# A change to a kernel

A Trainium2 kernel in raw Bass. Each change is traced through the code before it is run; then its result is given, and at the end why.

## The inputs

From the reference program:

~~~python
D_MODEL = 1024
BATCH = 1
SEQ = 512
DEPTH = 2
DEC_BATCH = 8
DEC_SEQ = 4
PAST_LEN = 256
PAGE_SIZE = 128
N_EVEN = (DEPTH + 1) // 2
N_ODD = DEPTH // 2
A_WIDTH = D_MODEL // 4
A_KERNEL = 3
DIL_GROUPS = ((128, 1), (512, 4), (2048, 16))
N_GROUPS_B = len(DIL_GROUPS)
HEADS_PER_GROUP = 4
HEAD_DIM = 64
B_QKV = N_GROUPS_B * HEADS_PER_GROUP * HEAD_DIM
B_OUT = HEADS_PER_GROUP * HEAD_DIM
IN_COLS = 3 * A_WIDTH + 3 * B_QKV
MIX_OUT = A_WIDTH + B_OUT
C_WIDTH = D_MODEL
C_KERNEL = 31
N_EXPERT_GROUPS = 4
EXPERTS_PER_GROUP = 8
N_EXPERTS = N_EXPERT_GROUPS * EXPERTS_PER_GROUP
TOP_K_IN_GROUP = 2
D_EXPERT = D_MODEL // 4
RMS_EPS = 1e-6
LN_EPS = 1e-5
NEG_INF = -1e30
kernel_name = "hybrid_shortconv_dilated_conformer_hmoe_step"
~~~

The reference program's inputs, by name, type and shape:

~~~text
x_prompt: float32 [1, 512, 1024]
x_sample: float32 [8, 4, 1024]
state_shortconv: float32 [1, 8, 2, 256]
cache_kv_w128: float32 [1, 8, 128, 2, 4, 64]
cache_kv_w512: float32 [1, 8, 256, 2, 4, 64]
cache_kv_w2048: float32 [1, 8, 256, 2, 4, 64]
state_conformer: float32 [1, 8, 30, 1024]
g_mix: float32 [2, 1024]
g_ffn: float32 [2, 1024]
g_final: float32 [1024]
w_in: float32 [1, 1024, 3072]
conv_a_w: float32 [1, 3, 256]
w_out: float32 [1, 512, 1024]
w_pw1: float32 [1, 1024, 2048]
b_pw1: float32 [1, 2048]
dw_w: float32 [1, 31, 1024]
dw_b: float32 [1, 1024]
ln_g: float32 [1, 1024]
ln_b: float32 [1, 1024]
w_pw2: float32 [1, 1024, 1024]
b_pw2: float32 [1, 1024]
w_router_group: float32 [2, 1024, 4]
b_router_group: float32 [2, 4]
w_router_expert: float32 [2, 1024, 32]
b_router_expert: float32 [2, 32]
w_gate: float32 [2, 32, 1024, 256]
w_up: float32 [2, 32, 1024, 256]
w_down: float32 [2, 32, 256, 1024]
~~~

## The kernel

This version passes the check below. Parts that the changes do not touch are left out, as marked.

~~~python
from contextlib import ExitStack
import concourse.bass as bass
import numpy as np
from concourse import mybir
F32 = mybir.dt.float32
BF16 = mybir.dt.bfloat16
I32 = mybir.dt.int32
ALU = mybir.AluOpType
ACT = mybir.ActivationFunctionType
AX = mybir.AxisListType
P = 128
D = 1024
KD = D // P
SEQ = 512
DEC_B, DEC_T = 8, 4
SAMPLES = DEC_B * DEC_T
TOK = SEQ + SAMPLES
TILES = 5
HALF = TOK // 2
ROWS = [P, P, P, P, SAMPLES]
GROUPS = 3
HD = 64
SCALE = HD ** -0.5
NEG = -1e30
EXPERTS = 32
EGROUPS = 4
# ... lines 27 to 36 stand in the diff
US = DEC_T + CK - 1
KEYS = [128, 256, 64]
KOFF = [0, 128, 384]
CACHED = 448
KV = 2 * CACHED + 4 * 256
C_ID, C_TRI, C_ONE, C_MEAN = 0, 128, 256, 384
C_SM = 512
C_SMALL = C_SM + CACHED + 3 * SAMPLES
# ... lines 45 to 51 stand in the diff
V_RB = V_DW + KD * CK
V_RW = V_RB + 72
V_END = V_RW + 2 * KD * 64
A_HT = 0
A_QK = A_HT + KD * TOK
A_V = A_QK + 12 * TOK
A_GB = A_V + TILES * 768
A_U = A_GB + 2 * TOK
A_YT = A_U + 2 * 514 + 2 * 48
# ... lines 61 to 74 left out
B_SIG = B_C + KD * TOK
B_WIN = B_SIG + 2 * TOK
B_STD = B_WIN + SAMPLES * CK
# ... lines 78 to 95 stand in the diff
    with ctx:
        def sb(name, shape, dt=F32):
# ... lines 98 to 104 stand in the diff
        cst = sb("cst", [P, C_END])
        sv = sb("sv", [P, V_END])
        ar = sb("ar", [P, ARENA])
        stat = sb("stat", [P, 3, 8])
        vec = sb("vec", [P, 64])
# ... lines 110 to 117 stand in the diff
            return a.rearrange(pat, **dims) if pat else a
        ident = cst[:, C_ID:C_ID + P]
        ones = cst[:, C_ONE:C_ONE + P]
        def bcast(ap, shape):
            return ap.to_broadcast(shape)
# ... lines 123 to 134 left out
        row_in = sem("row_in")
# ... lines 136 to 144 left out
        xn_ready = sem("xn_ready")
        turned = sem("turned")
# ... lines 147 to 194 left out
        class Moe:
            def __init__(self):
# ... lines 197 to 201 left out
                self.picks = sem("picks")
                self.ranks = sem("ranks")
# ... lines 204 to 217 stand in the diff
                self.at_done = sem("at_done")
                self.at_kept = sem("at_kept")
                self.down_done = sem("down_done")
                self.y_kept = sem("y_kept")
                self.y_out = [sem(f"y_out_{b}") for b in range(2)]
                self.gathered = [sem(f"gathered_{b}") for b in range(4)]
                self.all_out = sem("all_out")
# ... lines 225 to 231 stand in the diff
                self.at = sem(f"ex_at{n}")
                self.atk = sem(f"ex_atk{n}")
                self.down = sem(f"ex_down{n}")
                self.kept = sem(f"ex_kept{n}")
                self.out = sem(f"ex_out{n}")
                self.stored = sem(f"ex_stored{n}")
        moe, ex = Moe(), [Further(0), Further(1)]
# ... lines 239 to 252 left out
        cT = view(B_C, KD * TOK, "p (k t) -> p k t", k=KD)
        sigm = view(B_SIG, 2 * TOK, "p (h t) -> p h t", h=2)
        std = view(B_STD, TOK)
# ... lines 256 to 272 stand in the diff
            o = (A_XN0, M_XN, A_XN0, M_XN, M_HT)[call]
            return view(o, TILES * D, "p (i c) -> p i c", i=TILES)
        def wait_residual(eng, call, i=TILES - 1):
            if call == 0:
                eng.wait_ge(x_in_done, 16 * TILES)
            else:
                eng.wait_ge(x_updated, TILES * (call - 1) + i + 1)
# ... lines 280 to 284 left out
        def wait_conv(eng, k):
            eng.wait_ge(sconv_kept, k + 1)
            if k in PE_CONV:
                eng.wait_ge(pe_conv_kept, PE_CONV.index(k) + 1)
            else:
                eng.wait_ge(conv_done, k + 1 - sum(c < k for c in PE_CONV))
# ... lines 291 to 302 left out
        def _(sp):
            sp.dma_start(sv[:, :], smalls).then_inc(smalls_in, 16)
            sp.dma_start(cst[:, :], consts).then_inc(consts_in, 16)
            sp.dma_start(view(A_YT, 6 * P), masks).then_inc(masks_in, 16)
            sp.wait_ge(x_in_done, 16 * TILES)
            sp.dma_start(ring[:, 0, :], w_mix0[0]).then_inc(proj_w[0], 16)
            sp.dma_start(ring[:, 1, :], w_mix0[1]).then_inc(proj_w[1], 16)
            sp.dma_start(ring[:, 2, :], w_mix0[2]).then_inc(proj_w[2], 16)
            sp.wait_ge(zeros_out, 16 * 8)
            sp.dma_start(ring[:, 3, :], w_mix0[3]).then_inc(proj_w[3], 16)
            for c, m in enumerate((6, 12, 17)):
                n = KV * (3 if c < 2 else 2)
                sp.wait_ge(proj_done, m)
                sp.dma_start(ring[:, c, 0:n], kv_in[c, :, 0:n]).then_inc(kv_w[c], 16)
            sp.wait_ge(proj_done, 23)
            sp.dma_start(ring[:, 3, 0:4096], w_out).then_inc(wout_w, 16)
            def experts(n):
                for u in (2, 0, 1, 3) if n == 0 else (2, 3, 0, 1):
                    if n == 0:
                        if u < 3:
                            sp.wait_ge(so_done, 1)
                        else:
                            sp.wait_ge(wo_done, TILES)
                    elif u >= 2:
                        sp.wait_ge(z_done, 2 * KD)
                        sp.wait_ge(pe_conv_done, len(PE_CONV))
# ... lines 329 to 346 stand in the diff
                sp.dma_start(ring[:, c, 0:4096], w_pw1[c]).then_inc(pw1_w[c], 16)
            for c in range(2):
                sp.wait_ge(z_done, 4 * (c + 1))
                sp.dma_start(ring[:, c, 0:4096], w_pw2[c]).then_inc(pw2_w[c], 16)
            experts(1)
            for i in range(TILES):
                sp.wait_ge(y_ready, i + 1)
                sp.dma_start(y_out[P * i:P * i + ROWS[i], :], view(D * i, D, parts=ROWS[i])).then_inc(outs_done, 16)
            sp.wait_ge(outs_done, 16 * (TILES + 7))
        @block.gpsimd
        def _(pool):
            nc.gpsimd.memset(ring[:, 3, 0:D], 0.0).then_inc(zeros_made, 1)
            pool.wait_ge(zeros_made, 1)
            pool.wait_ge(proj_w[1], 16)
            for t in range(8):
                o = EXPERTS * JOB + P * t
                pool.dma_start(ys_dram[o:o + P, :], ring[:, 3, 0:D]).then_inc(zeros_out, 16)
# ... lines 364 to 367 left out
            nc.gpsimd.memset(ring[:, 2, R_QBD:R_QBD + 1536], 0.0).then_inc(pool_link, 1)
# ... lines 369 to 386 left out
            for n in range(16):
# ... lines 388 to 392 left out
                    pool.wait_ge(qz_ready, n)
                nc.gpsimd.tensor_copy(
# ... lines 395 to 431 stand in the diff
                    if q >= 4:
                        if k:
                            pool.wait_ge(x_updated, TILES * (2 * n + 1) + i - 1)
                        else:
# ... lines 436 to 442 stand in the diff
            pool.dma_start(cs[:, :, :, 0:CK - 1], st_c).then_inc(state_c_in, 16)
            for c in range(KD):
# ... lines 445 to 447 left out
                rows_ = cs[:, c, :, :]
# ... lines 449 to 454 left out
        def _(act):
            for i in range(TILES):
                act.dma_start(X[0:ROWS[i], i, :], x_in[P * i:P * i + ROWS[i], :]).then_inc(x_in_done, 16)
            links = [0]
            def link(ins):
                links[0] += 1
                ins.then_inc(act_link, 1)
                act.wait_ge(act_link, links[0])
            def norm(call):
                act.wait_ge(stats_set, 1)
                xn = xn_of(call)
                for i in range(TILES):
                    r = ROWS[i]
                    if call % 2 and i == TILES - 1:
                        act.wait_ge(pw2_done if call == 3 else wo_done, TILES)
# ... lines 470 to 475 left out
                    wait_residual(act, call, i)
                    link(nc.scalar.activation(xn[0:r, i, :], X[0:r, i, :], ACT.Square,
                                              accum_out=stat[0:r, 0, i:i + 1]))
                    nc.scalar.activation(stat[0:r, 1, i:i + 1], stat[0:r, 0, i:i + 1], ACT.Sqrt, scale=1.0 / D,
                                         bias=eps[0:r, 0:1]).then_inc(root_ready, 1)
                    if call < 4:
# ... lines 482 to 487 stand in the diff
                if 19 <= m <= 20:
                    continue
# ... lines 490 to 509 left out
                if m == 17:
# ... lines 511 to 513 left out
                    act.dma_start(v_out[SEQ:TOK, :], vS[0:SAMPLES, 4, :]).then_inc(outs_done, 16)
# ... lines 515 to 526 left out
            def exps(n):
# ... lines 528 to 533 left out
                nc.scalar.activation(sc, scores_of(n), ACT.Exp, bias=vec[:, 4 + n % 2:5 + n % 2],
                                     accum_out=vec[:, 6 + n % 2:7 + n % 2]).then_inc(exp_done, 1)
# ... lines 536 to 555 left out
            def experts(n):
                act.wait_ge(moe.routers, n + 1)
                nc.scalar.activation(view(M_R, TOK).rearrange("p (h t) -> p h t", h=2), psum[:, 0:2, 0:HALF],
                                     ACT.Copy).then_inc(moe.routers_kept, 1)
                act.wait_ge(moe.gshift, n + 1)
                g4 = view(M_R + 724, 20)
                nc.scalar.activation(g4, g4, ACT.Exp).then_inc(moe.gexp, 1)
# ... lines 563 to 576 stand in the diff
                        "a r c -> (a r) c")
                    for q in range(2):
# ... lines 579 to 598 stand in the diff
                                                     skip_runtime_bounds_check_because="at most MORE chunks")
# ... lines 600 to 615 stand in the diff
            act.wait_ge(outs_done, 16 * 5)
            norm(1)
            experts(0)
            norm(2)
            act.dma_start(brow, rows[0:1, :].to_broadcast([P, D])).then_inc(row_in, 16)
# ... lines 621 to 625 left out
            def keep_pe_conv(n):
                c = PE_CONV[n]
                act.wait_ge(pe_conv_done, n + 1)
                nc.scalar.activation(cT[:, c, 0:SEQ], psum[:, 6 + n, :], ACT.Identity,
                                     bias=sv[:, V_DWB + c:V_DWB + c + 1]).then_inc(pe_conv_kept, 1)
            for c in range(KD):
# ... lines 632 to 637 left out
                nc.scalar.activation(sigm[:, c % 2, :].rearrange("p (h t) -> p h t", h=2), psum[:, b:b + 2, 0:HALF],
                                     ACT.Sigmoid, bias=sv[:, V_BP1 + 8 + c:V_BP1 + 9 + c]).then_inc(sig_ready, 1)
# ... lines 640 to 668 left out
        def _(dve):
            links = [0]
            def link(ins):
                links[0] += 1
                ins.then_inc(dve_link, 1)
                dve.wait_ge(dve_link, links[0])
# ... lines 675 to 784 left out
            def combine(n):
                def update(i):
                    r = ROWS[i]
                    for k in range(2):
                        q = 2 * i + k
                        dve.wait_ge(moe.gathered[q % 4], 16 * ((3 if q % 4 < 2 else 2) * n + q // 4 + 1))
# ... lines 791 to 797 left out
            def experts(n):
                o = [M_R]
                def new(k, pat=None, **dims):
                    o[0] += k
                    return view(o[0] - k, k, pat, **dims)
                def const(c, k):
                    return cst[:, c:c + k]
                S5 = [P, TILES, EXPERTS]
# ... lines 806 to 809 left out
                em = new(160, "p (i e) -> p i e", i=TILES)
                tt = new(160, "p (i e) -> p i e", i=TILES)
                o1 = new(160, "p (i e) -> p i e", i=TILES)
                o2 = new(160, "p (i e) -> p i e", i=TILES)
                mk = new(160, "p (i e) -> p i e", i=TILES)
                rank = new(160, "p (i e) -> p i e", i=TILES)
# ... lines 816 to 829 stand in the diff
                    link(nc.vector.tensor_scalar(out, a, s1, s2, op0, op1))
                def red(out, a, op):
                    link(nc.vector.tensor_reduce(out, a, AX.X, op))
# ... lines 833 to 865 left out
                nc.vector.tensor_tensor(m2, m2, m1, ALU.subtract).then_inc(moe.eshift, 1)
# ... lines 867 to 875 left out
                for i in range(TILES):
                    tt_(base[:, i + 1, :], base[:, i, :], psum[:, 5, 32 * i:32 * i + 32], ALU.add)
                tt_(rank, psum[:, 6, 0:160].rearrange("p (i e) -> p i e", i=TILES), base[:, 0:TILES, :], ALU.add)
                cnt = base[:, TILES, :]
# ... lines 880 to 890 stand in the diff
                before(xb, extra, inc)
                ts_(d64, xb, 64.0, 64.0 * 31, ALU.mult, ALU.add)
                tt_(d64, d64, const(C_E64, 32), ALU.subtract)
                ts_(tt, rank, 64.0, None, ALU.is_ge)
                tt_(tt, tt, bcast(d64[:, None, :], S5), ALU.mult)
                tt_(tt, tt, bcast(const(C_E64, 32)[:, None, :], S5), ALU.add)
# ... lines 897 to 952 stand in the diff
            norm(2, combine(0))
            dve.wait_ge(xn_ready, 3 * TILES)
            dve.wait_ge(row_in, 16)
# ... lines 956 to 958 left out
            def glu(c):
# ... lines 960 to 971 left out
                nc.vector.scalar_tensor_tensor(
                    out=cs[:, c, :, CK - 1:US], in1=s[:, SEQ:TOK].rearrange("p (b t) -> p b t", b=DEC_B),
                    in0=psum[:, b + 1, SEQ - HALF:HALF].rearrange("p (b t) -> p b t", b=DEC_B),
                    scalar=ba, op0=ALU.add, op1=ALU.mult).then_inc(u_ready, 1)
# ... lines 976 to 1024 left out
        def _(pe):
            mm, tr = nc.tensor.matmul, nc.tensor.transpose
# ... lines 1027 to 1042 left out
            for m in range(23):
                b = 2 * (m % 3)
                chunk = 0 if m < 6 else 1 if m < 12 else 2 if m < 17 else 3
# ... lines 1046 to 1101 left out
            for bb in range(2):
                for s_, (rows_, g) in enumerate([(SAMPLES, g) for g in range(GROUPS)] + VT):
                    for q in range(4):
                        new = s_ < GROUPS
# ... lines 1106 to 1114 left out
            def scores(n):
# ... lines 1116 to 1124 left out
                at = 0
# ... lines 1126 to 1166 left out
            def project(call, src, blocks, weights, done):
# ... lines 1168 to 1187 left out
                pe.wait_ge(hT_ready, 10 * (call + 1))
# ... lines 1189 to 1193 left out
            def experts(n):
# ... lines 1195 to 1201 left out
                t.then_inc(moe.routers, 1)
                pe.wait_ge(moe.routers_kept, n + 1)
                for i in range(TILES):
                    r = ROWS[i]
                    t = mm(psum[0:r, 4, 36 * i:36 * i + 36], view(M_R + P * i, r), cst[:, C_SEL:C_SEL + 36],
                           start=True, stop=True)
                t.then_inc(moe.logits, 1)
                pe.wait_ge(moe.picks, n + 1)
# ... lines 1210 to 1250 stand in the diff
                            tr(psum[:, 7, 0:P], ave, ident).then_inc(ex[n].at, 1)
                            pe.wait_ge(ex[n].atk, before + c + 1)
                            for k in range(2):
# ... lines 1254 to 1287 stand in the diff
            pe.wait_ge(hT_ready, 30)
            hT2 = hT_of(2)
# ... lines 1290 to 1335 left out
def constants():
# ... lines 1337 to 1349 left out
    new = np.arange(32)
# ... lines 1351 to 1356 left out
    c[:, C_IOTAP:C_IOTAP + 32] = np.arange(32) + 100
    c[:, C_E64:C_E64 + 32] = 64 * np.arange(32)
    c[:, C_THR:C_THR + 8] = 64 * np.arange(1, 9)
    c[:, C_VALID:C_VALID + 5] = 1
# ... lines 1361 to 1366 stand in the diff
def prompt_masks():
    p = np.arange(P)
# ... lines 1369 to 1373 left out
    return np.concatenate([np.where(o, 0, NEG) for o in ok], 1).astype(np.float32)
# ... lines 1375 to 1377 left out
def kernel(**inputs):
# ... lines 1379 to 1406 left out
    moe = np.empty((2, EXPERTS, P, SLOT), np.float32)
# ... lines 1408 to 1441 left out
    prompt, new = kv[0:SEQ], kv[SEQ:].reshape(DEC_B, DEC_T, 2, 3, 4, HD)
# ... lines 1443 to 1449 left out
~~~

## The check

Each version is built for the chip and then run in the instruction-level simulator with its race detector on. The run must end, and the outputs must be finite and agree with the reference within bounds. A version can fail by a data race, a semaphore race, a deadlock, NaN or inf, wrong values, a read of memory that it has not written, or a refusal by the build. The simulator fills memory that was never written with NaN and refuses most reads of bytes that still belong to an earlier tile. The race detector takes semaphore waits and drains, with what follows from them, as order. Queue order serves between TensorE's matmuls and transposes, except in the row-tile case below; on another engine it does not order a compute instruction's write after an earlier compute instruction's read, whatever the distance. It also counts as data races, when nothing orders them, two engines on one PSUM bank and 32-partition quadrant, reads included; two matmuls from different row tiles of one tiling mode into one bank and quadrant; and two Pool instructions in which different Q7 cores both read or both write the same 16 partitions, the cores being counted from each operand's start partition. A wait on an engine's compute instruction covers its earlier compute instructions. Most reads of SBUF or PSUM bytes last written under another tensor's name are refused, padding included.

## Change 1, to the kernel above

~~~diff
--- before.py
+++ after.py
@@ -27,10 +27,10 @@
 FE = 256
 JOB = 64
 ASSIGNED = 2 * TOK
-XCOLS = ASSIGNED + JOB
 MORE = (ASSIGNED - 1) // JOB
 SLOT = 6144
 SLOTS = 4
+MSLOTS = SLOTS + 2
 CK = 31
 PE_CONV = (1, 4)
 UP = SEQ + CK - 1
@@ -45,7 +45,8 @@
 (C_IOTA, C_IOTAP, C_E64, C_THR, C_VALID, C_GI, C_GIP, C_SEL) = (
     C_SMALL, C_SMALL + 32, C_SMALL + 64, C_SMALL + 96, C_SMALL + 104, C_SMALL + 109, C_SMALL + 113,
     C_SMALL + 117)
-C_END = C_SEL + 36
+C_ROW, C_JOB, C_TOKEN = C_SEL + 36, C_SEL + 100, C_SEL + 148
+C_END = C_TOKEN + TILES
 V_GAIN = 0
 V_GPK = 32
 V_BP1, V_DWB, V_LNG, V_LNB, V_CA, V_DW = 48, 64, 72, 80, 88, 94
@@ -78,18 +79,21 @@
 B_ROW = B_STD + TOK
 M_XN = 0
 M_HT = TILES * D
-M_XS = 0
-M_STG = 9472
-M_XJ = M_STG + 2 * D
-M_SG = M_XJ + 2 * KD * JOB
+M_W = 0
+M_R = 2 * SLOT
+M_ROW = M_R + 2560
+M_JOB = M_ROW + 10 * JOB
+M_G = 2 * SLOT
+M_XT = M_G + D
+M_YG = M_G
+M_SG = M_XT + 3 * D
 M_ACT = M_SG + 2 * P
 M_AT = M_ACT + 2 * P
 M_Y = M_AT + 2 * P
-M_YG = M_Y + 2 * 512
-M_R = M_YG
-M_EX = M_YG
-M_GF = M_STG + D
-ARENA = max(B_ROW + D, A_YT + 4 * TOK, M_YG + 4 * D)
+M_EX = M_Y + 2 * 512
+M_EXT = M_EX + D
+M_GF = 2 * SLOT - D
+ARENA = max(B_ROW + D, A_YT + 4 * TOK, M_EXT + 512)
 def program(nc, x_in, w_mix0, kv_in, w_out, w_pw1, w_pw2, w_moe, smalls, consts, masks, rows, st_a, st_c,
             y_out, k_out, v_out, ua_p_out, ua_s_out, uc_p_out, uc_s_out):
     ctx = ExitStack()
@@ -98,7 +102,7 @@
             return ctx.enter_context(nc.sbuf_tensor(name, shape, dt))
         def sem(name):
             return ctx.enter_context(nc.semaphore(name))
-        xs_dram = nc.dram_tensor("rows_by_expert", (ASSIGNED, D), F32, kind="Internal").ap()
+        xn_dram = nc.dram_tensor("normed_rows", (TOK, D), F32, kind="Internal").ap()
         ys_dram = nc.dram_tensor("expert_outputs", ((EXPERTS + MORE) * JOB, D), F32, kind="Internal").ap()
         ring = sb("ring", [P, SLOTS, SLOT])
         X = sb("X", [P, TILES, D])
@@ -110,8 +114,12 @@
         mb = sb("mb", [P, P + 1280], BF16)
         eps = sb("eps", [P, 2])
         cw = sb("cw", [P, TILES, 2])
-        ix = sb("ix", [P, TILES, 4], I32)
-        jt = sb("jt", [1, 3 * EXPERTS], I32)
+        ix = sb("ix", [P, TILES, 2], I32)
+        tb = sb("tb", [P, 2 * MORE], I32)
+        rowi = sb("rowi", [P, 2 * TILES], I32)
+        ixg = sb("ixg", [P, 1], I32)
+        ixe = sb("ixe", [P, 1], I32)
+        jt = sb("jt", [1, 2 * EXPERTS], I32)
         psum = ctx.enter_context(nc.psum_tensor("psum", [P, 8, 512], F32))
         def view(off, n, pat=None, parts=P, **dims):
             a = ar[0:parts, off:off + n]
@@ -204,14 +212,17 @@
                 self.routers = sem("routers")
                 self.routers_kept = sem("routers_kept")
                 self.places = sem("places")
+                self.table = sem("table")
+                self.tokens = sem("tokens")
                 self.jobs = sem("jobs")
-                self.scattered = sem("scattered")
-                self.staged = [sem(f"staged_{b}") for b in range(6)]
-                self.st_turned = sem("st_turned")
-                self.xs_kept = sem("xs_kept")
-                self.xs_tail = sem("xs_tail")
-                self.w_in = [sem(f"w_in_{u}") for u in range(SLOTS)]
-                self.xj_ready = sem("xj_ready")
+                self.xn_out = sem("xn_out")
+                self.ix_ready = sem("ix_ready")
+                self.ix_seen = sem("ix_seen")
+                self.rows_seen = sem("rows_seen")
+                self.rows_in = sem("rows_in")
+                self.rows_turned = sem("rows_turned")
+                self.rows_kept = sem("rows_kept")
+                self.w_in = [sem(f"w_in_{u}") for u in range(MSLOTS)]
                 self.gu_done = sem("gu_done")
                 self.sg_ready = sem("sg_ready")
                 self.act_ready = sem("act_ready")
@@ -225,7 +236,10 @@
                 self.combined = sem("combined")
         class Further:
             def __init__(self, n):
+                self.ix = sem(f"ex_ix{n}")
                 self.rows = sem(f"ex_rows{n}")
+                self.turned = sem(f"ex_turned{n}")
+                self.turns_kept = sem(f"ex_turns_kept{n}")
                 self.gu = sem(f"ex_gu{n}")
                 self.sg = sem(f"ex_sg{n}")
                 self.act = sem(f"ex_act{n}")
@@ -256,17 +270,26 @@
         brow = view(B_ROW, D)
         win = [view(o, SAMPLES * CK, "p (b i j) -> p b i j", b=DEC_B, i=DEC_T) for o in (B_WIN, B_ROW)]
         gfin = view(M_GF, D)
-        xsT = view(M_XS, KD * XCOLS, "p (k t) -> p k t", k=KD)
-        stg = [view(M_STG + D * b, D) for b in range(2)] + [view(M_YG + D * b, D) for b in range(4)]
-        xj = [view(M_XJ + 512 * b, 512, "p (k t) -> p k t", k=KD) for b in range(2)]
+        xg = view(M_G, D)
+        xt = [view(M_XT + D * v, D, "p (k t) -> p k t", k=KD) for v in range(3)]
         sg = [view(M_SG + P * b, P) for b in range(2)]
         av = [view(M_ACT + P * b, P) for b in range(2)]
         aT = [view(M_AT + P * b, P) for b in range(2)]
         yj = [view(M_Y + 512 * b, 512) for b in range(2)]
         yg = [view(M_YG + D * b, D) for b in range(4)]
-        xe = view(M_EX, 512, "p (k t) -> p k t", k=KD)
+        xe = view(M_EX, D, parts=JOB)
+        xeT = view(M_EXT, 512, "p (k t) -> p k t", k=KD)
+        ye = view(M_EX, 512)
         sge, ave, aTe = (view(M_EX + 512 + P * b, P) for b in range(3))
-        ye = view(M_EX + 896, 512)
+        def slot(u):
+            return ring[:, u, :] if u < SLOTS else view(M_W + SLOT * (u - SLOTS), SLOT)
+        def loads_before(n, u):
+            return n * len(range(u, EXPERTS, MSLOTS))
+        def over_experts(eng, body):
+            body(0, True, MSLOTS)
+            with eng.Fori(1, EXPERTS // MSLOTS) as it:
+                body(it, False, MSLOTS)
+            body(EXPERTS // MSLOTS, False, EXPERTS % MSLOTS)
         def hT_of(call):
             return view(M_HT if call % 2 else A_HT, KD * TOK, "p (k t) -> p k t", k=KD)
         def xn_of(call):
@@ -329,18 +352,18 @@
                     else:
                         sp.wait_ge(pw2_done, TILES)
                     sp.dma_start(ring[:, u, :], w_moe[n, u]).then_inc(moe.w_in[u], 16)
-                sp.wait_ge(moe.jobs, n + 1)
-                sp.wait_ge(moe.scattered, 160 * (n + 1))
-                for t in range(9):
-                    if t >= 6:
-                        sp.wait_ge(moe.st_turned, 18 * n + 2 * (t - 5))
-                    r = min(P, ASSIGNED - P * t)
-                    sp.dma_start(stg[t % 6][0:r, :], xs_dram[P * t:P * t + r, :]).then_inc(moe.staged[t % 6], 16)
-                with sp.Fori(1, EXPERTS // SLOTS) as it:
-                    for u in range(SLOTS):
-                        sp.wait_ge(moe.down_done, 4 * it + (EXPERTS * n + u - 3))
-                        sp.dma_start(ring[:, u, :], w_moe[n, bass.ds(4 * it + u, 1), :, :].rearrange(
+                sp.wait_ge(moe.xn_out, 16 * TILES * (n + 1))
+                sp.wait_ge(moe.routers, n + 1)
+                for u in range(SLOTS, MSLOTS):
+                    sp.dma_start(slot(u), w_moe[n, u]).then_inc(moe.w_in[u], 16)
+                def weights(it, jobs):
+                    for u in range(jobs):
+                        sp.wait_ge(moe.down_done, MSLOTS * it + (EXPERTS * n + u + 1 - MSLOTS))
+                        sp.dma_start(slot(u), w_moe[n, bass.ds(MSLOTS * it + u, 1), :, :].rearrange(
                             "a p c -> (a p) c")).then_inc(moe.w_in[u], 16)
+                with sp.Fori(1, EXPERTS // MSLOTS) as it:
+                    weights(it, MSLOTS)
+                weights(EXPERTS // MSLOTS, EXPERTS % MSLOTS)
             experts(0)
             sp.wait_ge(moe.all_out, 1)
             for c in range(4):
@@ -395,37 +418,38 @@
                     qz[hh][64 * hh:64 * hh + 64, :, :],
                     qkT[64 * hh:64 * hh + 64, h // 2:6:2, P * i:P * i + P]).then_inc(qz_ready, 1)
             def experts(n):
-                pool.wait_ge(moe.places, n + 1)
-                for i in range(TILES):
-                    for k in range(2):
-                        pool.indirect_dma_start(
-                            xs_dram, bass.IndirectOffsetOnAxis(ix[0:ROWS[i], i, k:k + 1], 0),
-                            xn_of(2 * n + 1)[0:ROWS[i], i, :], None).then_inc(moe.scattered, 16)
-                pool.wait_ge(moe.xs_tail, n + 1)
+                pool.wait_ge(moe.tokens, n + 1)
                 pool.wait_ge(moe.jobs, n + 1)
-                def rows_of(it, u, first):
-                    at = pool.value_load(jt[0:1, bass.ds(4 * it + u, 1)], min_val=0, max_val=ASSIGNED)
-                    if not first or u >= 2:
-                        pool.wait_ge(moe.gu_done, 4 * it + (EXPERTS * n + u - 1))
-                    nc.gpsimd.tensor_copy(xj[u % 2], xsT[:, :, bass.ds(at, JOB)]).then_inc(moe.xj_ready, 1)
+                pool.wait_ge(moe.xn_out, 16 * TILES * (n + 1))
+                def rows_of(pair, first=False):
+                    if not first:
+                        pool.wait_ge(moe.rows_turned, pair + 16 * n)
+                    nc.gpsimd.tensor_copy(ixg[:, 0:1], tb[:, bass.ds(pair, 1)]).then_inc(moe.ix_ready, 1)
+                    pool.wait_ge(moe.ix_ready, pair + (16 * n + 1))
+                    pool.sem_inc(moe.ix_seen, 1)
+                    pool.indirect_dma_start(xg, None, xn_dram, bass.IndirectOffsetOnAxis(ixg[:, 0:1], 0)
+                                            ).then_inc(moe.rows_in, 16)
                 def further_rows(it, u):
-                    at, chunks, before = (pool.value_load(jt[0:1, bass.ds(4 * it + (EXPERTS * w + u), 1)],
-                                                          min_val=0, max_val=ASSIGNED) for w in range(3))
+                    chunks, before = (pool.value_load(jt[0:1, bass.ds(MSLOTS * it + (EXPERTS * w + u), 1)],
+                                                      min_val=0, max_val=MORE) for w in range(2))
                     with pool.If(chunks > 0):
                         with pool.Fori(0, chunks) as c:
-                            pool.wait_ge(ex[n].down, before + c + 1)
-                            o = nc.s_assert_within(at + JOB * c + JOB, 0, ASSIGNED,
-                                                   skip_runtime_bounds_check_because="the chunk has a row")
-                            nc.gpsimd.tensor_copy(xe, xsT[:, :, bass.ds(o, JOB)]).then_inc(ex[n].rows, 1)
-                def job_rows(it, first):
-                    for u in range(SLOTS + 1):
-                        if u < SLOTS:
-                            rows_of(it, u, first)
-                        if u:
-                            further_rows(it, u - 1)
-                job_rows(0, True)
-                with pool.Fori(1, EXPERTS // SLOTS) as it:
-                    job_rows(it, False)
+                            pool.wait_ge(ex[n].stored, before + c + 1)
+                            o = nc.s_assert_within(before + c + MORE, MORE, 2 * MORE - 1,
+                                                   skip_runtime_bounds_check_because="at most MORE chunks")
+                            nc.gpsimd.tensor_copy(ixe[0:JOB, 0:1], tb[0:JOB, bass.ds(o, 1)]).then_inc(ex[n].ix, 1)
+                            pool.wait_ge(ex[n].ix, before + c + 1)
+                            pool.sem_inc(moe.ix_seen, 1)
+                            pool.indirect_dma_start(xe, None, xn_dram, bass.IndirectOffsetOnAxis(ixe[0:JOB, 0:1], 0)
+                                                    ).then_inc(ex[n].rows, 16)
+                def body(it, first, jobs):
+                    for v in range(jobs // 2):
+                        if jobs == MSLOTS:
+                            rows_of(3 * it + (v + 1))
+                        further_rows(it, 2 * v)
+                        further_rows(it, 2 * v + 1)
+                rows_of(0, True)
+                over_experts(pool, body)
                 pool.wait_ge(moe.all_out, n + 1)
                 for q in range(2 * TILES):
                     i, k = q // 2, q % 2
@@ -436,7 +460,7 @@
                             pool.wait_ge(moe.combined, TILES * n + i - 1)
                     pool.indirect_dma_start(
                         yg[q % 4][0:ROWS[i], :], None, ys_dram,
-                        bass.IndirectOffsetOnAxis(ix[0:ROWS[i], i, 2 + k:3 + k], 0)).then_inc(moe.gathered[q % 4], 16)
+                        bass.IndirectOffsetOnAxis(ix[0:ROWS[i], i, k:k + 1], 0)).then_inc(moe.gathered[q % 4], 16)
             experts(0)
             pool.wait_ge(hT_ready, 30)
             nc.gpsimd.memset(cu[:, :, 0:CK - 1], 0.0).then_inc(pool_link, 1)
@@ -482,6 +506,9 @@
                         act.wait_ge(inv_ready, TILES * call + i + 1)
                         nc.scalar.activation(xn[0:r, i, :], X[0:r, i, :], ACT.Copy,
                                              scale=stat[0:r, 2, i:i + 1]).then_inc(xn_ready, 1)
+                    if call % 2:
+                        act.wait_ge(xn_ready, TILES * call + i + 1)
+                        act.dma_start(xn_dram[P * i:P * i + r, :], xn[0:r, i, :]).then_inc(moe.xn_out, 16)
             norm(0)
             for m in range(23):
                 b = 2 * (m % 3)
@@ -563,14 +590,12 @@
                 act.wait_ge(moe.eshift, n + 1)
                 nc.scalar.activation(vec[:, 30:35], vec[:, 25:30], ACT.Exp).then_inc(moe.eexp, 1)
                 act.sem_inc(ex[n].kept, 1)
+                act.sem_inc(ex[n].stored, 1)
                 act.wait_ge(moe.jobs, n + 1)
-                if n == 1:
-                    act.wait_ge(moe.st_turned, 36)
-                    act.dma_start(gfin, rows[1:2, :].to_broadcast([P, D])).then_inc(row_in, 16)
                 def silu(it, u, first):
-                    act.wait_ge(moe.gu_done, 4 * it + (EXPERTS * n + u + 1))
+                    act.wait_ge(moe.gu_done, MSLOTS * it + (EXPERTS * n + u + 1))
                     if not first or u >= 2:
-                        act.wait_ge(moe.act_ready, 4 * it + (EXPERTS * n + u - 1))
+                        act.wait_ge(moe.act_ready, MSLOTS * it + (EXPERTS * n + u - 1))
                     nc.scalar.activation(sg[u % 2], psum[:, u % 2, 0:P], ACT.Silu).then_inc(moe.sg_ready, 1)
                 def store(job, y, done):
                     rows = ys_dram.rearrange("(j r) c -> j r c", r=JOB)[bass.ds(job, 1), :, :].rearrange(
@@ -579,20 +604,20 @@
                         act.dma_start(rows[:, 512 * q:512 * q + 512], y[64 * q:64 * q + 64, :]).then_inc(done, 16)
                 def keep_y(it, u, first):
                     b = u % 2
-                    act.wait_ge(moe.down_done, 4 * it + (EXPERTS * n + u + 1))
+                    act.wait_ge(moe.down_done, MSLOTS * it + (EXPERTS * n + u + 1))
                     if not first or u >= 2:
-                        act.wait_ge(moe.y_out[b], 64 * it + (512 * n + 32 * (u // 2)))
+                        act.wait_ge(moe.y_out[b], 32 * (MSLOTS // 2) * it + (512 * n + 32 * (u // 2)))
                     nc.scalar.activation(yj[b], psum[:, 4 + b, :], ACT.Copy).then_inc(moe.y_kept, 1)
-                    act.wait_ge(moe.y_kept, 4 * it + (EXPERTS * n + u + 1))
-                    store(4 * it + u, yj[b], moe.y_out[b])
+                    act.wait_ge(moe.y_kept, MSLOTS * it + (EXPERTS * n + u + 1))
+                    store(MSLOTS * it + u, yj[b], moe.y_out[b])
                 def further(it, u):
-                    chunks, before = (act.value_load(jt[0:1, bass.ds(4 * it + (EXPERTS * w + u), 1)],
+                    chunks, before = (act.value_load(jt[0:1, bass.ds(MSLOTS * it + (EXPERTS * (w - 1) + u), 1)],
                                                      min_val=0, max_val=MORE) for w in (1, 2))
                     with act.If(chunks > 0):
                         with act.Fori(0, chunks) as c:
                             act.wait_ge(ex[n].gu, before + c + 1)
                             nc.scalar.activation(sge, psum[:, 6, 0:P], ACT.Silu).then_inc(ex[n].sg, 1)
-                            act.wait_ge(ex[n].down, before + c + 2)
+                            act.wait_ge(ex[n].down, before + c + 1)
                             nc.scalar.activation(ye, psum[:, 6, :], ACT.Copy).then_inc(ex[n].kept, 1)
                             act.wait_ge(ex[n].kept, before + c + 2)
                             job = nc.s_assert_within(before + c + EXPERTS, EXPERTS, EXPERTS + MORE - 1,
@@ -600,16 +625,16 @@
                             store(job, ye, ex[n].out)
                             act.wait_ge(ex[n].out, 32 * (before + c) + 32)
                             act.sem_inc(ex[n].stored, 1)
-                def body(it, first):
-                    for u in range(SLOTS + 1):
-                        if u < SLOTS:
+                def body(it, first, jobs):
+                    for u in range(jobs + 1):
+                        if u < jobs:
                             silu(it, u, first)
                         if u:
                             further(it, u - 1)
                             keep_y(it, u - 1, first)
-                body(0, True)
-                with act.Fori(1, EXPERTS // SLOTS) as it:
-                    body(it, False)
+                over_experts(act, body)
+                if n == 1:
+                    act.dma_start(gfin, rows[1:2, :].to_broadcast([P, D])).then_inc(row_in, 16)
                 for b in range(2):
                     act.wait_ge(moe.y_out[b], 512 * (n + 1))
                 act.sem_inc(moe.all_out, 1)
@@ -816,14 +841,14 @@
                 base = new(192, "p (i e) -> p i e", i=6)
                 bigger = new(256, "p (e m) -> p e m", m=8)
                 one = new(32)
-                off = new(32)
                 extra = new(32)
                 inc = new(32)
                 xb = new(32)
                 d64 = new(32)
                 gmax, gsum, gval, gidx = vec[:, 0:5], vec[:, 5:10], vec[:, 10:15], vec[:, 15:20]
                 m1, m2, eidx = vec[:, 20:25], vec[:, 25:30], vec[:, 35:40]
-                place = vec[:, 40:60].rearrange("p (i k) -> p i k", i=TILES)
+                place = vec[:, 40:50].rearrange("p (i k) -> p i k", i=TILES)
+                row, job = vec[:, 50:60], stat.rearrange("p a b -> p (a b)")[:, 8:18]
                 def tt_(out, a, b, op):
                     link(nc.vector.tensor_tensor(out, a, b, op))
                 def ts_(out, a, s1, s2, op0, op1=ALU.bypass):
@@ -880,11 +905,6 @@
                 def before(out, counts, incl):
                     link(nc.vector.tensor_tensor_scan(incl, counts, one, 0.0, ALU.add, ALU.bypass))
                     tt_(out, incl, counts, ALU.subtract)
-                before(off, cnt, inc)
-                tt_(tt, rank, bcast(off[:, None, :], S5), ALU.add)
-                for k, oh in enumerate((o1, o2)):
-                    tt_(em, oh, tt, ALU.mult)
-                    red(place[:, :, k], em, ALU.add)
                 tt_(bigger, bcast(cnt[:, :, None], [P, EXPERTS, 8]),
                     bcast(const(C_THR, 8)[:, None, :], [P, EXPERTS, 8]), ALU.is_gt)
                 red(extra, bigger, ALU.add)
@@ -897,56 +917,74 @@
                 tt_(tt, tt, rank, ALU.add)
                 for k, oh in enumerate((o1, o2)):
                     tt_(em, oh, tt, ALU.mult)
-                    red(place[:, :, 2 + k], em, ALU.add)
-                nc.vector.tensor_copy(ix[:, :, :], place).then_inc(moe.places, 1)
-                for w, row in enumerate((off, extra, xb)):
-                    last = nc.vector.tensor_copy(jt[0:1, EXPERTS * w:EXPERTS * (w + 1)], row[0:1, :])
-                    if w < 2:
-                        link(last)
-                last.then_inc(moe.jobs, 1)
-                for t in range(9):
-                    r = min(P, ASSIGNED - P * t)
+                    red(place[:, :, k], em, ALU.add)
+                flat = vec[:, 40:50]
+                R = view(M_ROW, 10 * JOB, "p (i r) -> p i r", i=10)
+                C = view(M_JOB, 480, "p (i j) -> p i j", i=10)
+                link(nc.vector.tensor_copy(ix[:, :, :], place))
+                link(nc.vector.tensor_scalar(rowi[:, :], ix[:, :, :].rearrange("p i k -> p (i k)"), JOB - 1, None,
+                                             ALU.bitwise_and))
+                link(nc.vector.tensor_copy(row, rowi[:, :]))
+                tt_(job, flat, row, ALU.subtract)
+                tt_(R, bcast(const(C_ROW, JOB)[:, None, :], [P, 10, JOB]), bcast(row[:, :, None], [P, 10, JOB]),
+                    ALU.is_equal)
+                tt_(C, bcast(const(C_JOB, 48)[:, None, :], [P, 10, 48]), bcast(job[:, :, None], [P, 10, 48]),
+                    ALU.is_equal)
+                byt = view(M_JOB, 480, "p (i j) -> p i j", i=TILES)
+                nc.vector.tensor_tensor(byt, byt, bcast(const(C_TOKEN, TILES)[:, :, None], [P, TILES, 96]), ALU.mult
+                                        ).then_inc(moe.places, 1)
+                link(nc.vector.tensor_copy(jt[0:1, 0:EXPERTS], extra[0:1, :]))
+                nc.vector.tensor_copy(jt[0:1, EXPERTS:2 * EXPERTS], xb[0:1, :]).then_inc(moe.jobs, 1)
+                dve.wait_ge(moe.table, n + 1)
+                link(nc.vector.tensor_copy(tb[:, 0:MORE], psum[:, 7, 0:MORE]))
+                nc.vector.tensor_copy(tb[0:JOB, MORE:2 * MORE], psum[0:JOB, 7, MORE:2 * MORE]).then_inc(moe.tokens, 1)
+                def keep_rows(pair, v, sem_at, wait_used):
+                    dve.wait_ge(moe.rows_turned, pair + (16 * n + 1))
+                    if wait_used:
+                        dve.wait_ge(moe.gu_done, sem_at)
                     for h in range(2):
-                        q = 2 * t + h
-                        dve.wait_ge(moe.st_turned, 18 * n + q + 1)
                         g = sv[:, V_GPK + 8 * n + 4 * h:V_GPK + 8 * n + 4 * h + 4]
                         nc.vector.tensor_tensor(
-                            xsT[:, 4 * h:4 * h + 4, P * t:P * t + r],
-                            psum[:, q % 4, :].rearrange("p (k t) -> p k t", k=4)[:, :, 0:r],
-                            bcast(g[:, :, None], [P, 4, r]), ALU.mult).then_inc(moe.xs_kept, 1)
-                dve.wait_ge(moe.xs_kept, 18 * (n + 1))
-                nc.vector.memset(xsT[:, :, ASSIGNED:XCOLS], 0.0).then_inc(moe.xs_tail, 1)
-                dve.wait_ge(moe.jobs, n + 1)
+                            xt[v][:, 4 * h:4 * h + 4, :],
+                            psum[:, 3 + 4 * h, :].rearrange("p (k t) -> p k t", k=4),
+                            bcast(g[:, :, None], [P, 4, P]), ALU.mult).then_inc(moe.rows_kept, 1)
+                keep_rows(0, 0, None, False)
                 def gate_up(it, u, first):
-                    dve.wait_ge(moe.sg_ready, 4 * it + (EXPERTS * n + u + 1))
+                    dve.wait_ge(moe.sg_ready, MSLOTS * it + (EXPERTS * n + u + 1))
                     if not first or u >= 2:
-                        dve.wait_ge(moe.at_done, 4 * it + (EXPERTS * n + u - 1))
+                        dve.wait_ge(moe.at_done, MSLOTS * it + (EXPERTS * n + u - 1))
                     nc.vector.tensor_tensor(av[u % 2], sg[u % 2], psum[:, u % 2, P:2 * P], ALU.mult
                                             ).then_inc(moe.act_ready, 1)
                 def keep_at(it, u, first):
-                    dve.wait_ge(moe.at_done, 4 * it + (EXPERTS * n + u + 1))
+                    dve.wait_ge(moe.at_done, MSLOTS * it + (EXPERTS * n + u + 1))
                     if not first or u >= 2:
-                        dve.wait_ge(moe.down_done, 4 * it + (EXPERTS * n + u - 1))
-                    nc.vector.tensor_copy(aT[u % 2], psum[:, 2 + u % 2, 0:P]).then_inc(moe.at_kept, 1)
+                        dve.wait_ge(moe.down_done, MSLOTS * it + (EXPERTS * n + u - 1))
+                    nc.vector.tensor_copy(aT[u % 2], psum[:, 2, 0:P]).then_inc(moe.at_kept, 1)
                 def further(it, u):
-                    chunks, before = (dve.value_load(jt[0:1, bass.ds(4 * it + (EXPERTS * w + u), 1)],
+                    chunks, before = (dve.value_load(jt[0:1, bass.ds(MSLOTS * it + (EXPERTS * (w - 1) + u), 1)],
                                                      min_val=0, max_val=MORE) for w in (1, 2))
                     with dve.If(chunks > 0):
                         with dve.Fori(0, chunks) as c:
+                            dve.wait_ge(ex[n].turned, before + c + 1)
+                            nc.vector.tensor_tensor(
+                                xeT, psum[:, 7, :].rearrange("p (k t) -> p k t", k=KD),
+                                bcast(sv[:, V_GPK + 8 * n:V_GPK + 8 * n + 8][:, :, None], [P, KD, JOB]), ALU.mult
+                                ).then_inc(ex[n].turns_kept, 1)
                             dve.wait_ge(ex[n].sg, before + c + 1)
                             nc.vector.tensor_tensor(ave, sge, psum[:, 6, P:2 * P], ALU.mult).then_inc(ex[n].act, 1)
                             dve.wait_ge(ex[n].at, before + c + 1)
                             nc.vector.tensor_copy(aTe, psum[:, 7, 0:P]).then_inc(ex[n].atk, 1)
-                def steps(it, first):
-                    gate_up(it, 0, first)
-                    for u in range(1, SLOTS + 1):
-                        if u < SLOTS:
+                def body(it, first, jobs):
+                    for u in range(jobs + 1):
+                        if u < jobs:
                             gate_up(it, u, first)
-                        further(it, u - 1)
-                        keep_at(it, u - 1, first)
-                steps(0, True)
-                with dve.Fori(1, EXPERTS // SLOTS) as it:
-                    steps(it, False)
+                        if u % 2 and jobs == MSLOTS:
+                            v = u // 2 + 1
+                            keep_rows(3 * it + v, v % 3, MSLOTS * it + (EXPERTS * n + u - 3), not first or u >= 5)
+                        if u:
+                            further(it, u - 1)
+                            keep_at(it, u - 1, first)
+                over_experts(dve, body)
             dve.wait_ge(outs_done, 16 * 5)
             norm(1, add_from_psum(1, wo_done))
             experts(0)
@@ -1210,41 +1248,56 @@
                 mk = view(M_R + TOK + 180 + 40 + 4 * 160, 160)
                 mm(psum[:, 5, 0:160], ones, mk, start=True, stop=True)
                 mm(psum[:, 6, 0:160], cst[:, C_TRI:C_TRI + P], mk, start=True, stop=True).then_inc(moe.ranks, 1)
-                for t_ in range(9):
-                    r = min(P, ASSIGNED - P * t_)
-                    pe.wait_ge(moe.staged[t_ % 6], 16 * ((2 if t_ % 6 < 3 else 1) * n + t_ // 6 + 1))
-                    rows_ = stg[t_ % 6].rearrange("t (d k) -> t k d", k=KD)
+                pe.wait_ge(moe.places, n + 1)
+                R = view(M_ROW, 10 * JOB, "p (i r) -> p i r", i=10)
+                C = view(M_JOB, 480, "p (i j) -> p i j", i=10)
+                for i in range(10):
+                    r = ROWS[i // 2]
                     for h in range(2):
-                        q = 2 * t_ + h
-                        if q >= 4:
-                            pe.wait_ge(moe.xs_kept, 18 * n + q - 3)
-                        for k in range(4):
-                            t = tr(psum[:, q % 4, P * k:P * k + r], rows_[0:r, 4 * h + k, :], ident[0:r, 0:r])
-                        t.then_inc(moe.st_turned, 1)
-                pe.sem_inc(ex[n].down, 1)
+                        w = MORE if h else 2 * MORE
+                        t = mm(psum[64 * h:64 * h + 64, 7, 0:w], R[0:r, i, :], C[0:r, i, 32 * h:32 * h + w],
+                               start=i == 0, stop=i == 9)
+                t.then_inc(moe.table, 1)
                 pe.wait_ge(moe.jobs, n + 1)
+                def turn_rows(pair, first=False):
+                    pe.wait_ge(moe.rows_in, 16 * pair + (256 * n + 16))
+                    if not first:
+                        pe.wait_ge(moe.rows_kept, 2 * pair + 32 * n)
+                    rows_ = xg.rearrange("t (d k) -> t k d", k=KD)
+                    for k in range(KD):
+                        o = P * (k % 4)
+                        t = tr(psum[:, 3 + 4 * (k // 4), o:o + P], rows_[:, k, :], ident)
+                    t.then_inc(moe.rows_turned, 1)
                 def gate_up(it, u, first):
-                    pe.wait_ge(moe.w_in[u], 16 * it + (128 * n + 16))
-                    pe.wait_ge(moe.xj_ready, 4 * it + (EXPERTS * n + u + 1))
+                    pe.wait_ge(moe.w_in[u], 16 * it + (16 * loads_before(n, u) + 16))
+                    pe.wait_ge(moe.rows_kept, MSLOTS * it + (EXPERTS * n + 2 * (u // 2) + 2))
                     if not first or u >= 2:
-                        pe.wait_ge(moe.act_ready, 4 * it + (EXPERTS * n + u - 1))
-                    w = ring[:, u, 0:4096].rearrange("p (k f c) -> p k f c", k=KD, f=2)
+                        pe.wait_ge(moe.act_ready, MSLOTS * it + (EXPERTS * n + u - 1))
+                    w = slot(u)[:, 0:4096].rearrange("p (k f c) -> p k f c", k=KD, f=2)
                     for k in range(KD):
                         for f in range(2):
-                            t = mm(psum[64 * f:64 * f + 64, u % 2, 0:2 * P], xj[u % 2][:, k, :], w[:, k, f, :],
+                            t = mm(psum[64 * f:64 * f + 64, u % 2, 0:2 * P],
+                                   xt[u // 2][:, k, 64 * (u % 2):64 * (u % 2) + 64], w[:, k, f, :],
                                    start=k == 0, stop=k == KD - 1)
                     t.then_inc(moe.gu_done, 1)
-                def further(it, u):
-                    chunks, before = (pe.value_load(jt[0:1, bass.ds(4 * it + (EXPERTS * w + u), 1)],
+                def further(it, u, last):
+                    chunks, before = (pe.value_load(jt[0:1, bass.ds(MSLOTS * it + (EXPERTS * (w - 1) + u), 1)],
                                                     min_val=0, max_val=MORE) for w in (1, 2))
-                    w = ring[:, u, 0:4096].rearrange("p (k f c) -> p k f c", k=KD, f=2)
+                    w = slot(u)[:, 0:4096].rearrange("p (k f c) -> p k f c", k=KD, f=2)
                     with pe.If(chunks > 0):
                         with pe.Fori(0, chunks) as c:
+                            pe.wait_ge(moe.rows_kept, MSLOTS * it + (EXPERTS * n + 2 * min((u + 1) // 2 + 1, last)))
+                            pe.wait_ge(ex[n].rows, 16 * (before + c) + 16)
+                            pe.sem_inc(moe.rows_seen, 1)
+                            rows_ = xe.rearrange("t (d k) -> t k d", k=KD)
+                            for k in range(KD):
+                                t = tr(psum[:, 7, JOB * k:JOB * k + JOB], rows_[:, k, :], ident[0:JOB, 0:JOB])
+                            t.then_inc(ex[n].turned, 1)
                             pe.wait_ge(ex[n].kept, before + c + 1)
-                            pe.wait_ge(ex[n].rows, before + c + 1)
+                            pe.wait_ge(ex[n].turns_kept, before + c + 1)
                             for k in range(KD):
                                 for f in range(2):
-                                    t = mm(psum[64 * f:64 * f + 64, 6, 0:2 * P], xe[:, k, :], w[:, k, f, :],
+                                    t = mm(psum[64 * f:64 * f + 64, 6, 0:2 * P], xeT[:, k, :], w[:, k, f, :],
                                            start=k == 0, stop=k == KD - 1)
                             t.then_inc(ex[n].gu, 1)
                             pe.wait_ge(ex[n].act, before + c + 1)
@@ -1254,34 +1307,35 @@
                                 for h in range(2):
                                     o = 4096 + D * k + 512 * h
                                     t = mm(psum[64 * h:64 * h + 64, 6, :], aTe[:, 64 * k:64 * k + 64],
-                                           ring[:, u, o:o + 512], start=k == 0, stop=k == 1)
+                                           slot(u)[:, o:o + 512], start=k == 0, stop=k == 1)
                             t.then_inc(ex[n].down, 1)
                 def turn_act(it, u, first):
-                    pe.wait_ge(moe.act_ready, 4 * it + (EXPERTS * n + u + 1))
+                    pe.wait_ge(moe.act_ready, MSLOTS * it + (EXPERTS * n + u + 1))
+                    if not first or u:
+                        pe.wait_ge(moe.at_kept, MSLOTS * it + (EXPERTS * n + u))
+                    tr(psum[:, 2, 0:P], av[u % 2], ident).then_inc(moe.at_done, 1)
+                def down(it, u, first):
+                    pe.wait_ge(moe.at_kept, MSLOTS * it + (EXPERTS * n + u + 1))
                     if not first or u >= 2:
-                        pe.wait_ge(moe.at_kept, 4 * it + (EXPERTS * n + u - 1))
-                    tr(psum[:, 2 + u % 2, 0:P], av[u % 2], ident).then_inc(moe.at_done, 1)
-                def down(it, u, first):
-                    pe.wait_ge(moe.at_kept, 4 * it + (EXPERTS * n + u + 1))
-                    if not first or u >= 2:
-                        pe.wait_ge(moe.y_kept, 4 * it + (EXPERTS * n + u - 1))
+                        pe.wait_ge(moe.y_kept, MSLOTS * it + (EXPERTS * n + u - 1))
                     for k in range(2):
                         for h in range(2):
                             o = 4096 + D * k + 512 * h
                             t = mm(psum[64 * h:64 * h + 64, 4 + u % 2, :], aT[u % 2][:, 64 * k:64 * k + 64],
-                                   ring[:, u, o:o + 512], start=k == 0, stop=k == 1)
+                                   slot(u)[:, o:o + 512], start=k == 0, stop=k == 1)
                     t.then_inc(moe.down_done, 1)
-                def body(it, first):
-                    for u in range(SLOTS + 1):
-                        if u < SLOTS:
+                def body(it, first, jobs):
+                    for u in range(jobs + 1):
+                        if u < jobs:
                             gate_up(it, u, first)
+                        if u % 2 and jobs == MSLOTS:
+                            turn_rows(3 * it + (u // 2 + 1))
                         if u:
-                            further(it, u - 1)
+                            further(it, u - 1, 4 if jobs == MSLOTS else 1)
                             turn_act(it, u - 1, first)
                             down(it, u - 1, first)
-                body(0, True)
-                with pe.Fori(1, EXPERTS // SLOTS) as it:
-                    body(it, False)
+                turn_rows(0, True)
+                over_experts(pe, body)
             experts(0)
             for i in range(TILES):
                 turn(2, i)
@@ -1361,6 +1415,9 @@
     c[SAMPLES:, C_VALID + 4] = 0
     c[:, C_GI:C_GI + 4] = np.arange(4)
     c[:, C_GIP:C_GIP + 4] = np.arange(4) + 100
+    c[:, C_ROW:C_ROW + JOB] = np.arange(JOB)
+    c[:, C_JOB:C_JOB + 48] = JOB * np.concatenate([np.arange(0, 32, 2), np.arange(32, 48), np.arange(1, 32, 2)])
+    c[:, C_TOKEN:C_TOKEN + TILES] = p[:, None] + P * np.arange(TILES)
     for h in range(2):
         c[64 * h:64 * h + 36, C_SEL:C_SEL + 36] = np.eye(36)
     return c
~~~

### Trace

1. Hunks in order.
- Constants: XCOLS goes, MSLOTS=6 arrives; C_ROW, C_JOB, C_TOKEN are appended to cst.
- Arena: M_W holds weight slots 4 and 5 (0..12288); M_R, M_ROW, M_JOB, M_G, M_XT and the M_EX group follow.
- Tensors: xn_dram replaces xs_dram; ix shrinks; tb, rowi, ixg, ixe are new; jt holds two tables.
- Semaphores: the scatter and staging set goes; table, tokens, xn_out, ix_ready, rows_in, rows_turned, rows_kept and others arrive.
- SP: loads slots 4 and 5, then six slots per trip. Pool: gathers rows by pair. ACT: stores xn to DRAM and loads gfin later.
- DVE: builds one-hot R and C, reads the table from bank 7, keeps rows from banks 3 and 7.
- PE: table matmul, turn_rows, a transpose in `further`, act transposes in bank 2 only.
- constants(): fills the new columns.

2. Space, in bytes per partition, with the visible B_ part not setting the maximum. ring 98304, X 20480, ar 19712*4=78848, cst 1326*4=5304, sv 1438*4=5752, stat 96, vec 256, mb 2816, eps 8, cw 40, ix 40, tb 128, rowi 40, ixg and ixe 8, jt 256: 212376, against about 208 KiB. B_C is left out, so `B_ROW + D` cannot be formed.

3. Do the scratch views collide? The `new` calls end at M_R+2332, under 2560; R is 14848..15488 and C 15488..15968. xg (12288..13312) lies on scratch, but Pool waits on `moe.tokens`, a DVE increment after all scratch work. xt[1] lies on xb and R; keep_rows(1) waits rows_turned, which PE gives after `moe.table` and `moe.jobs`. Ordered.

4. The `job` view takes stat columns 8..17, which hold roots and two inverses. ACT read those before xn_ready, and the router logits depend on all five tiles, so nothing live is overwritten. The next norm's Sqrt follows x_updated.

5. Table. C_JOB columns 0..15 are even jobs, 16..31 are jobs 32..47, 32..47 are odd jobs. Half h=0 writes partitions 0..63, width 32; h=1 writes 64..127, width 16. Each half starts at i=0 in its own quadrants, and the PSUM page of the Trainium skill clears bits per bank and written quadrant, so the halves do not clear each other. tb[64:128, 16:32] is never written, and ixe reads `tb[0:JOB, ...]` only. Unused rows give token 0, a legal row.

6. Is the bitwise_and legal? Its input and output are int32; the skill describes raw-bit immediates in this mode. The value 63 and the default second op rest on the builder, with nothing printed against them.

7. Pool pairs: pair 0 first, then 3*it+1..3*it+3 for it=0..4, reaching 15. Pair 1 waits rows_turned>=1, pair 15 waits 15. ixg is overwritten only after the earlier gather was consumed. xn_out reaches 80 per call before any gather.

8. xt reuse. Pair 3 goes to xt[0] at it=0, u=5 and waits gu_done>=2, exactly jobs 0 and 1. Pair 4 (it=1, u=1) waits 6+1-3=4, jobs 2 and 3. Pair 15 (it=4, u=5) waits 26, jobs 24 and 25. Right.

9. Weight slots. SP at it=1, u=0 waits down_done>=1; at it=5, u=1 it waits 26. loads_before(1,u) is 6 for u=0,1 and 5 for others. Slots 4 and 5 wait xn_out and routers, so xn and hT are free. Whether a left-out DMA still reads bytes above 9472 there is not printed. gfin (11264..12288) is loaded after ACT has passed down_done 32.

10. DVE lost its explicit wait on moe.jobs before value_load. keep_rows(0) waits rows_turned, and PE waited moe.jobs before turning, so the jt writes precede it.

11. The `further` semaphores. `stored` starts at 1 from ACT, so chunk 0 passes; later chunks wait for the previous store. `kept` starts at 1, and PE's before+c+1 fits. The removed initial `down` increment matches ACT's before+c+1. xe is transposed before sge, ave or ye overwrite it: each of those follows ex.gu.

12. Bank 7 is shared by turn_rows (`psum[:, 3 + 4 * (k // 4), ...]`) and the `further` transposes. Does PE wait until DVE has read the turned rows? At it=0, loop u=1, PE issues gate_up(1), turn_rows(1), then further(0). Pairs 0 and 1 are now turned, so rows_kept must reach 4. Inside `further`, u=0: `2 * min((u + 1) // 2 + 1, last)` = 2*min(1,4) = 2. That covers pair 0 only.

13. Remaining jobs of a full trip: job 1 needs 4 and waits 4; job 2 needs 6 and waits 4; job 3 needs 6 and waits 6; job 4 needs 8 and waits 6; job 5 needs 8 and waits 8. At it=2, job 0 needs 16 and waits 14. The last short body has no turn_rows; cap 1 gives 2, which suffices. So the count is short for every even job of a full trip.

14. Can another wait close it? `ex[n].rows` comes from a Pool gather that waited ix and stored, plus rows_turned>=1 from rows_of(1); none follows DVE's read of pair 1. gate_up(1) waited rows_kept>=2 only. The kept and turns_kept waits stand after the transpose into bank 7. DVE meanwhile runs gate_up(1), which waits on ACT's sg_ready, and only then keep_rows(1), whose h=1 read is bank 7. PE's `tr(psum[:, 7, JOB * k:...])` may therefore overwrite the bank before or during that read. The PSUM page asks for a guard by bank and quadrant, and here all four quadrants are shared.

15. The path runs only where `chunks > 0`, an even-numbered expert below 30 with more than 64 rows. The mean is 1088/32 = 34; the input skew is not printed. A second chunk of the same expert is safe, since stored follows DVE's further, which is after keep_rows.

16. Deadlock. Pool, PE, DVE and ACT all handle row pairs and further chunks in the same order; DVE's keep_rows at u=5 needs gu_done two pairs back. No cycle appears.

17. Weighing: the slots, table and pair counts hold. The one fault is the short rows_kept count, an unordered PE write against a DVE read of bank 7, conditional on an overfull even expert. The forecast is a data race on bank 7; if no such expert overflows, the version should pass.

Verdict before the run: it fails with a data race (chance of passing: 41 in 100).

### Result

The version failed with a data race.

~~~text
PsumBankConflict: PSUM bank conflict (core 0): DVE READ(psum) and the earlier PE WRITE(psum) both use PSUM bank 7, partitions 0-31, and nothing orders them: the earlier instruction is PE instruction #2887 and engine DVE is only synchronized with PE instructions through #2879.
Prior Instruction I-11889 :  PE Matmult out=[dt.float32@psum_set+4032:[[4096, 128], [1, 64]]] in=[dt.float32@cst_set:[[1326, 64], [1, 64]], dt.float32@ar_set+18183:[[19712, 64], [8, 128]]] start_tensor_calc=True stop_tensor_calc=True is_transpose=True tile_size=(64, 128) tile_position=(0, 0)  update:S[ex_turned1]++1
Current Instruction I-7041 : DVE TensorTensor out=[dt.float32@ar_set+15872:[[19712, 128], [1, 512]]] in=[dt.float32@psum_set+3584:[[4096, 128], [1, 512]], dt.float32@sv_set+44:[[1438, 128], [1, 4], [0, 128]]] op=AluOpType.mult  update:S[rows_kept]++1
~~~

## Trying a fix

Step 13 already has this fault. The prior write, `ex_turned1` at 4032, is the last `further` transpose, columns 448 to 511 of bank 7. The current read writes 15872, the second half of `xt[2]`, so it is `keep_rows` with `v` 2, and PE stood at `further(it, 2)`.

~~~diff
--- before.py
+++ after.py
@@ -1287,5 +1287,5 @@
                     with pe.If(chunks > 0):
                         with pe.Fori(0, chunks) as c:
-                            pe.wait_ge(moe.rows_kept, MSLOTS * it + (EXPERTS * n + 2 * min((u + 1) // 2 + 1, last)))
+                            pe.wait_ge(moe.rows_kept, MSLOTS * it + (EXPERTS * n + 2 * min(u // 2 + 2, last)))
                             pe.wait_ge(ex[n].rows, 16 * (before + c) + 16)
                             pe.sem_inc(moe.rows_seen, 1)
~~~

For jobs 0 to 5 the wait now asks for 4, 4, 6, 6, 8 and 8, which equals the pairs turned by then; the short body keeps 2. DVE runs `keep_rows` before its own `further`, and its `sg_ready` and `at_done` waits need only work that PE issued earlier, so no cycle appears. The remaining risk is a later fault in the chunk path that this race hid. Chance of passing: 86 in 100.

The patched version passed the check.

The run bears out the cause: with this one wait changed the race is gone, and no later fault or deadlock appeared, though the patched version was not run on a chip. The values 4 to 8 above are twice the pairs turned, not the pairs themselves, because `keep_rows` raises `rows_kept` twice per pair. The patch cures the fault, since PE now waits for DVE's own read of bank 7. It gives up no part of the change, only the unsafe overlap of that read with the chunk's transposes. No other printed place needs the same mend.

## Why change 1 failed

The rule is the Trainium skill's, on its PSUM page: two engines must be kept apart by bank and quadrant, so a borrower of bank 7 has to wait for the last read of what was put there. Before the change only `further` used bank 7 in the expert loops, and `ex[n].atk` ordered its reads.

A chip could be harmed: that page says that a TensorE write and a VectorE read on one bank and quadrant at the same time collide, and that the read mostly returns wrong data. The transposes can also replace rows not yet read.

The trace in hindsight. Steps 12 and 13 decided it, and both hold. Step 12 worked out `further` for job 0; the reported pair is the one that step 13 lists as "job 2 needs 6 and waits 4". Step 14 rightly found no other wait that closes it.

Step 9's `down_done` 32 is the count within one call; `gfin` is loaded in the second call, where ACT has waited for 64. Step 16 counts ACT among the engines that handle row pairs, but of the row pairs and the further chunks ACT handles only the chunks. Step 4 says that ACT read the roots and the inverses; in the printed code ACT writes the roots and reads only the inverses. Step 2 could not form `B_ROW + D`, and step 9 left open an unprinted DMA.

The result settles step 15's doubt: in the second call an even-numbered expert did have more than 64 rows. The message does not show whether the first call also has such an expert. The patched version bears out steps 6 and 16: the build accepts `bitwise_and`, and no deadlock appeared.

To carry over. When a rarely taken branch borrows a PSUM bank from a software-pipelined step, tabulate its wait for every loop index against the number of fills already issued to that bank, because a rounding such as `(u + 1) // 2` can be short for one parity only.
